# Norm spreads and rotary rotations in the projection phase: second PSUM pair for the key spreads, rotations delayed by one group

A Trainium2 kernel in raw Bass, reviewed for correctness before it was run.

## The reference

~~~python
import jax, jax.numpy as jnp
from jax import lax
import numpy as np
D_MODEL = 1024
BATCH = 1
SEQ = 512
DEPTH = 1
DEC_BATCH = 8
DEC_SEQ = 4
PAST_LEN = 2048
PAGE_SIZE = 128
H_A = 8
NOPE_DIM = 64
ROPE_DIM = 32
V_DIM = 64
Q_LORA = 768
KV_LORA = 256
MLA_THETA = 10000.0
H_B = 8
HD_B = 64
ROT_B = HD_B // 4
ROPE_THETA = 500000.0
DILATIONS = ((128, 1), (512, 4), (2048, 16))
WIN_MAX = 2048
BAND_BLOCK = 128
Q_BLOCK = 128
D_FF = -(-8 * D_MODEL // (3 * 256)) * 256
PLE_DIM = 256
EPS = 1e-6
NEG_INF = -1e30
B_WIDTH = H_B * HD_B
_A_END = Q_LORA + KV_LORA + ROPE_DIM
SPLIT_POINTS = (Q_LORA, Q_LORA + KV_LORA, _A_END, _A_END + B_WIDTH, _A_END + 2 * B_WIDTH)
IN_WIDTH = _A_END + 3 * B_WIDTH
MIX_WIDTH = H_A * V_DIM + H_B * HD_B
kernel_name = 'hybrid_mla_dilated_swa_decoder_step'
def rmsnorm(x, g):
    xf = x.astype(jnp.float32)
    y = xf * lax.rsqrt(jnp.mean(xf * xf, axis=-1, keepdims=True) + EPS)
    return (y * g.astype(jnp.float32)).astype(x.dtype)
def rope(x, pos, theta):
    half = x.shape[-1] // 2
    inv = theta ** (-jnp.arange(half, dtype=jnp.float32) / half)
    ang = pos.astype(jnp.float32)[:, None] * inv[None, :]
    cos, sin = jnp.cos(ang), jnp.sin(ang)
    if x.ndim == 4:
        cos, sin = cos[:, None], sin[:, None]
    xf = x.astype(jnp.float32)
    x1, x2 = xf[..., :half], xf[..., half:]
    return jnp.concatenate([x1 * cos - x2 * sin, x2 * cos + x1 * sin], axis=-1).astype(x.dtype)
def partial_rope(x, pos):
    return jnp.concatenate([rope(x[..., :ROT_B], pos, ROPE_THETA), x[..., ROT_B:]], axis=-1)
def softmax_stats(s):
    m = jnp.max(s, axis=-1, keepdims=True)
    e = jnp.exp(s - m)
    den = jnp.sum(e, axis=-1, keepdims=True)
    return e / den, (m + jnp.log(den))[..., 0]
def project_mixers(h, pos, lw):
    lead = h.shape[:-1]
    a = rmsnorm(h, lw['g_attn'])
    cq, ckv, kr, qs, ks, vs = jnp.split(a @ lw['w_in'], SPLIT_POINTS, axis=-1)
    q = (rmsnorm(cq, lw['g_qa']) @ lw['w_qb']).reshape(*lead, H_A, NOPE_DIM + ROPE_DIM)
    q_nope = rmsnorm(q[..., :NOPE_DIM], lw['g_qn'])
    q_rope = rope(rmsnorm(q[..., NOPE_DIM:], lw['g_qr']), pos, MLA_THETA)
    latent = rmsnorm(ckv, lw['g_kva'])
    k_rope = rope(rmsnorm(kr, lw['g_kr']), pos, MLA_THETA)
    qs = partial_rope(rmsnorm(qs.reshape(*lead, H_B, HD_B), lw['g_qs']), pos)
    ks = partial_rope(rmsnorm(ks.reshape(*lead, H_B, HD_B), lw['g_ks']), pos)
    vs = vs.reshape(*lead, H_B, HD_B)
    return q_nope, q_rope, latent, k_rope, qs, ks, vs
def decompress(latent, lw):
    kv = (latent @ lw['w_kvb']).reshape(*latent.shape[:-1], H_A, NOPE_DIM + V_DIM)
    return rmsnorm(kv[..., :NOPE_DIM], lw['g_kn']), kv[..., NOPE_DIM:]
def mla_prompt(q_nope, q_rope, latent, k_rope, lw):
    B, S = q_nope.shape[:2]
    k_nope, v = decompress(latent, lw)
    scale = (NOPE_DIM + ROPE_DIM) ** -0.5
    nq = S // Q_BLOCK
    qn_b = q_nope.reshape(B, nq, Q_BLOCK, H_A, NOPE_DIM).transpose(1, 0, 2, 3, 4)
    qr_b = q_rope.reshape(B, nq, Q_BLOCK, H_A, ROPE_DIM).transpose(1, 0, 2, 3, 4)
    kpos = jnp.arange(S)
    def block(args):
        qn, qr, i = args
        s = (jnp.einsum('bqhd,bkhd->bhqk', qn, k_nope)
             + jnp.einsum('bqhr,bkr->bhqk', qr, k_rope)).astype(jnp.float32) * scale
        qpos = i * Q_BLOCK + jnp.arange(Q_BLOCK)
        s = jnp.where(kpos[None, :] <= qpos[:, None], s, NEG_INF)
        p, _ = softmax_stats(s)
        return jnp.einsum('bhqk,bkhd->bqhd', p.astype(v.dtype), v)
    o = lax.map(block, (qn_b, qr_b, jnp.arange(nq)))
    return o.transpose(1, 0, 2, 3, 4).reshape(B, S, H_A * V_DIM)
def mla_sample(q_nope, q_rope, lat_new, kr_new, cache_latent, cache_krope, layer, page_table, lw):
    DB, DS = q_nope.shape[:2]
    past = page_table.shape[1] * PAGE_SIZE
    scale = (NOPE_DIM + ROPE_DIM) ** -0.5
    mask = jnp.arange(past + DS)[None, :] <= past + jnp.arange(DS)[:, None]
    def one(args):
        pt, qn, qr, lat_n, kr_n = args
        lat = jnp.concatenate([cache_latent[layer, pt].reshape(past, KV_LORA).astype(lat_n.dtype), lat_n], 0)
        kr = jnp.concatenate([cache_krope[layer, pt].reshape(past, ROPE_DIM).astype(kr_n.dtype), kr_n], 0)
        k_nope, v = decompress(lat, lw)
        s = (jnp.einsum('qhd,khd->hqk', qn, k_nope)
             + jnp.einsum('qhr,kr->hqk', qr, kr)).astype(jnp.float32) * scale
        s = jnp.where(mask[None], s, NEG_INF)
        p, _ = softmax_stats(s)
        return jnp.einsum('hqk,khd->qhd', p.astype(v.dtype), v)
    o = lax.map(one, (page_table, q_nope, q_rope, lat_new, kr_new))
    return o.reshape(DB, DS, H_A * V_DIM)
def merge_dilations(outs, lses):
    w = jax.nn.softmax(jnp.stack(lses, 0), axis=0)
    o = jnp.einsum('gbsh,gbshd->bshd', w, jnp.stack(outs, 0).astype(jnp.float32))
    return o.astype(outs[0].dtype)
def dilated_prompt_one(q, k, v, d, steps):
    B, S, H, Dh = q.shape
    M = S // d
    nb = -(-M // BAND_BLOCK)
    Mp = nb * BAND_BLOCK
    n = B * d
    def to_strided(x):
        x = x.reshape(B, M, d, H, Dh).transpose(0, 2, 1, 3, 4).reshape(n, M, H, Dh)
        return jnp.pad(x, ((0, 0), (0, Mp - M), (0, 0), (0, 0)))
    def to_band(x):
        x = jnp.pad(x, ((0, 0), (BAND_BLOCK, 0), (0, 0), (0, 0))).reshape(n, nb + 1, BAND_BLOCK, H, Dh)
        return jnp.concatenate([x[:, :-1], x[:, 1:]], axis=2)
    qb = to_strided(q).reshape(n, nb, BAND_BLOCK, H, Dh)
    kb = to_band(to_strided(k))
    vb = to_band(to_strided(v))
    s = jnp.einsum('nbqhd,nbkhd->nbhqk', qb, kb).astype(jnp.float32) * (Dh ** -0.5)
    qi = jnp.arange(BAND_BLOCK)[:, None]
    ki = jnp.arange(2 * BAND_BLOCK)[None, :]
    dist = qi + BAND_BLOCK - ki
    kidx = jnp.arange(nb)[:, None, None] * BAND_BLOCK + ki[None] - BAND_BLOCK
    valid = (dist >= 0) & (dist <= steps) & (kidx >= 0)
    s = jnp.where(valid[None, :, None], s, NEG_INF)
    p, lse = softmax_stats(s)
    o = jnp.einsum('nbhqk,nbkhd->nbqhd', p.astype(vb.dtype), vb).reshape(n, Mp, H, Dh)[:, :M]
    o = o.reshape(B, d, M, H, Dh).transpose(0, 2, 1, 3, 4).reshape(B, S, H, Dh)
    lse = lse.transpose(0, 1, 3, 2).reshape(n, Mp, H)[:, :M]
    lse = lse.reshape(B, d, M, H).transpose(0, 2, 1, 3).reshape(B, S, H)
    return o, lse
def dilated_prompt(q, k, v):
    outs, lses = [], []
    for window, d in DILATIONS:
        o, lse = dilated_prompt_one(q, k, v, d, window // d)
        outs.append(o)
        lses.append(lse)
    return merge_dilations(outs, lses)
def dilated_sample(q, k_new, v_new, k_buf, v_buf):
    DS = q.shape[1]
    L = k_buf.shape[1]
    K = jnp.concatenate([k_buf.astype(k_new.dtype), k_new], axis=1)
    V = jnp.concatenate([v_buf.astype(v_new.dtype), v_new], axis=1)
    outs, lses = [], []
    for window, d in DILATIONS:
        steps = window // d
        idx = L + jnp.arange(DS)[:, None] - d * jnp.arange(steps + 1)[None, :]
        valid = idx >= 0
        idx_c = jnp.clip(idx, 0)
        kg = K[:, idx_c]
        vg = V[:, idx_c]
        s = jnp.einsum('bqhd,bqnhd->bhqn', q, kg).astype(jnp.float32) * (HD_B ** -0.5)
        s = jnp.where(valid[None, None], s, NEG_INF)
        p, lse = softmax_stats(s)
        outs.append(jnp.einsum('bhqn,bqnhd->bqhd', p.astype(vg.dtype), vg))
        lses.append(lse.transpose(0, 2, 1))
    keep = min(WIN_MAX, L + DS)
    return merge_dilations(outs, lses), K[:, -keep:], V[:, -keep:]
def layer_tail(h, o_a, o_b, p_l, lw):
    lead = h.shape[:-1]
    mixed = jnp.concatenate([rmsnorm(o_a, lw['g_oa']),
                             rmsnorm(o_b.reshape(*lead, B_WIDTH), lw['g_ob'])], axis=-1)
    h = h + mixed @ lw['w_o']
    f = rmsnorm(h, lw['g_ffn'])
    h = h + (jax.nn.silu(f @ lw['w_gate']) * (f @ lw['w_up'])) @ lw['w_down']
    gate = jax.nn.sigmoid(rmsnorm(h, lw['g_ple']) @ lw['w_ple_gate'] + lw['b_ple_gate'])
    return h + gate * (p_l @ lw['w_ple_proj'])
def setup_inputs(seed: int = 0) -> dict:
    key = jax.random.key(seed)
    keys = list(jax.random.split(key, 40))
    f32 = jnp.float32
    def nrm(shape, scale=1.0):
        return jax.random.normal(keys.pop(), shape, f32) * scale
    def gain(n):
        return 1.0 + 0.05 * jax.random.normal(keys.pop(), (DEPTH, n), f32)
    def dense(i, o):
        return nrm((DEPTH, i, o), i ** -0.5)
    n_pages = PAST_LEN // PAGE_SIZE
    n_used = DEC_BATCH * n_pages
    n_pool = n_used + max(1, n_used // 4)
    win_buf = min(WIN_MAX, PAST_LEN)
    page_table = jax.random.permutation(keys.pop(), n_pool)[:n_used].reshape(DEC_BATCH, n_pages).astype(jnp.int32)
    return {
        'x_prompt': nrm((BATCH, SEQ, D_MODEL)),
        'x_sample': nrm((DEC_BATCH, DEC_SEQ, D_MODEL)),
        'cache_latent': nrm((DEPTH, n_pool, PAGE_SIZE, KV_LORA)),
        'cache_krope': nrm((DEPTH, n_pool, PAGE_SIZE, ROPE_DIM)),
        'cache_swa_k': nrm((DEPTH, DEC_BATCH, win_buf, H_B, HD_B)),
        'cache_swa_v': nrm((DEPTH, DEC_BATCH, win_buf, H_B, HD_B)),
        'page_table': page_table,
        'p_prompt': nrm((DEPTH, BATCH, SEQ, PLE_DIM)),
        'p_sample': nrm((DEPTH, DEC_BATCH, DEC_SEQ, PLE_DIM)),
        'g_attn': gain(D_MODEL),
        'w_in': dense(D_MODEL, IN_WIDTH),
        'g_qa': gain(Q_LORA),
        'w_qb': dense(Q_LORA, H_A * (NOPE_DIM + ROPE_DIM)),
        'g_kva': gain(KV_LORA),
        'w_kvb': dense(KV_LORA, H_A * (NOPE_DIM + V_DIM)),
        'g_qn': gain(NOPE_DIM),
        'g_qr': gain(ROPE_DIM),
        'g_kn': gain(NOPE_DIM),
        'g_kr': gain(ROPE_DIM),
        'g_qs': gain(HD_B),
        'g_ks': gain(HD_B),
        'g_oa': gain(H_A * V_DIM),
        'g_ob': gain(B_WIDTH),
        'w_o': dense(MIX_WIDTH, D_MODEL),
        'g_ffn': gain(D_MODEL),
        'w_gate': dense(D_MODEL, D_FF),
        'w_up': dense(D_MODEL, D_FF),
        'w_down': dense(D_FF, D_MODEL),
        'g_ple': gain(D_MODEL),
        'w_ple_gate': dense(D_MODEL, D_MODEL),
        'b_ple_gate': nrm((DEPTH, D_MODEL), 0.02),
        'w_ple_proj': dense(PLE_DIM, D_MODEL),
    }
def reference(x_prompt, x_sample, cache_latent, cache_krope, cache_swa_k, cache_swa_v, page_table,
              p_prompt, p_sample, g_attn, w_in, g_qa, w_qb, g_kva, w_kvb, g_qn, g_qr, g_kn, g_kr,
              g_qs, g_ks, g_oa, g_ob, w_o, g_ffn, w_gate, w_up, w_down, g_ple, w_ple_gate,
              b_ple_gate, w_ple_proj):
    past = page_table.shape[1] * PAGE_SIZE
    pos_p = jnp.arange(x_prompt.shape[1])
    pos_s = past + jnp.arange(x_sample.shape[1])
    hp, hs = x_prompt, x_sample
    lat_p, kr_p, swk_p, swv_p = [], [], [], []
    lat_s, kr_s, swk_s, swv_s = [], [], [], []
    for l in range(DEPTH):
        lw = {'g_attn': g_attn[l], 'w_in': w_in[l], 'g_qa': g_qa[l], 'w_qb': w_qb[l],
              'g_kva': g_kva[l], 'w_kvb': w_kvb[l], 'g_qn': g_qn[l], 'g_qr': g_qr[l],
              'g_kn': g_kn[l], 'g_kr': g_kr[l], 'g_qs': g_qs[l], 'g_ks': g_ks[l],
              'g_oa': g_oa[l], 'g_ob': g_ob[l], 'w_o': w_o[l], 'g_ffn': g_ffn[l],
              'w_gate': w_gate[l], 'w_up': w_up[l], 'w_down': w_down[l], 'g_ple': g_ple[l],
              'w_ple_gate': w_ple_gate[l], 'b_ple_gate': b_ple_gate[l], 'w_ple_proj': w_ple_proj[l]}
        qn, qr, lat, kr, qs, ks, vs = project_mixers(hp, pos_p, lw)
        o_a = mla_prompt(qn, qr, lat, kr, lw)
        o_b = dilated_prompt(qs, ks, vs)
        keep = min(WIN_MAX, ks.shape[1])
        lat_p.append(lat)
        kr_p.append(kr)
        swk_p.append(ks[:, -keep:])
        swv_p.append(vs[:, -keep:])
        hp = layer_tail(hp, o_a, o_b, p_prompt[l], lw)
        qn, qr, lat, kr, qs, ks, vs = project_mixers(hs, pos_s, lw)
        o_a = mla_sample(qn, qr, lat, kr, cache_latent, cache_krope, l, page_table, lw)
        o_b, k_buf, v_buf = dilated_sample(qs, ks, vs, cache_swa_k[l], cache_swa_v[l])
        lat_s.append(lat)
        kr_s.append(kr)
        swk_s.append(k_buf)
        swv_s.append(v_buf)
        hs = layer_tail(hs, o_a, o_b, p_sample[l], lw)
    return (hp, hs, jnp.stack(lat_p), jnp.stack(kr_p), jnp.stack(swk_p), jnp.stack(swv_p),
            jnp.stack(lat_s), jnp.stack(kr_s), jnp.stack(swk_s), jnp.stack(swv_s))
_drawn_inputs = setup_inputs
def setup_inputs(seed=0):
    import zlib
    import numpy as np
    out = dict(_drawn_inputs(seed))
    spreads = {}
    factors = {'g_qr': 5.034, 'g_kn': 2.971, 'g_ple': 8.0, 'b_ple_gate': 52.78}
    for name, (base, spread) in spreads.items():
        noise = np.random.default_rng([zlib.crc32(name.encode()), seed]).standard_normal(out[name].shape)
        drawn = base * np.exp(spread * noise) if base else spread * noise
        out[name] = __import__('jax').numpy.asarray(drawn.astype(out[name].dtype))
    for name, factor in factors.items():
        out[name] = (out[name] * factor).astype(out[name].dtype)
    return out
~~~

## The kernel before

This version passed the check below.

Parts that the change does not touch are left out, as marked.

~~~python
from contextlib import ExitStack
import concourse.bass as bass
from concourse import mybir
F32 = mybir.dt.float32
F32R = mybir.dt.float32r
I32 = mybir.dt.int32
ACT = mybir.ActivationFunctionType
ALU = mybir.AluOpType
AX = mybir.AxisListType
ADD_ALL = bass.bass_isa.ReduceOp.add
MAX_ALL = bass.bass_isa.ReduceOp.max
P = 128
D = 1024
KD = D // P
NP_ = 512
NB, NQ = 8, 4
NS = NB * NQ
T = NP_ + NS
HT = T // 2
H = 8
NOPE, ROPE, HQ = 64, 32, 96
QL, KVL = 768, 256
KQ, KC = QL // P, KVL // P
DFF = 2816
KF = DFF // P
HD = 64
HP = H // 2
PAST, PAGE = 2048, 128
NPG = PAST // PAGE
POOL = 160
PLE = 256
EPS = 1e-6
NEG = -1e30
SC_A = HQ ** -0.5
SC_B = HD ** -0.5
NIN = 21
NU = 17
U_CQ, U_LAT, U_KR, U_QS, U_KS = 0, 6, 8, 9, 13
HALVES = (12, 10)
SLOT = HALVES[0] * P
REC = 512
STR = (PAST - REC) // 16
NKW = 896 + NS
LOOP_LINKS = 9
NT_W = 9
PR = 8
C_ONE, C_RS, C_RQ, C_ID, C_Z = (i * P for i in range(5))
C_MA = 5 * P
Z_64, Z_96, Z_CQ, Z_LAT = (C_Z + 32 * i for i in range(4))
C_MB = C_MA + 512
C_CS = C_MB + 512
C_SS = C_CS + T
C_CQ = C_SS + T
C_SQ = C_CQ + T
C_MN = C_SQ + T
C_MW = C_MN + NB * 32
C_MX = C_MW + 896
NC_ = C_MX + NB * 32
C_W, W_ROW = C_MW, 32
G_ATT, G_FFN, G_PLE, B_PLE, G_QA, G_KVA, G_Q, G_K, G_QS, G_KS, G_OA, G_OB, G_EPS, NG = (
    0, 8, 16, 24, 32, 38, 40, 41, 42, 43, 44, 48, 52, 53)
W_IN, W_QB = 0, NIN
W_O = W_QB + H
W_GU = W_O + KD
W_DN = W_GU + 2 * HALVES[0]
W_GU2 = W_DN + KD
W_DN2 = W_GU2 + 2 * HALVES[1]
W_PL = W_DN2 + KD
def build(nc, x, cst, gains, win, wqb, wk, wv, wkt, wo, wgu, wdn, wdn2, wpl, plt, pgt, pgk, pgl, ck, cv, pt,
          y, o_lat, o_kr, o_ks, o_vs, o_ck, o_cv):
    with ExitStack() as ctx:
        place = [-(-nc.sbuf_base // 32) * 32]
        def at(name, shape, off, dt=F32):
            return nc.alloc_sbuf_tensor_at(name, shape, dt, offset=off)
        def room(cols):
            off = place[0]
            place[0] = off + -(-cols * 4 // 32) * 32
            assert place[0] <= nc.sbuf_usable_end, place[0]
            return off
        def sb(name, shape, dt=F32):
            n = 1
            for x in shape[1:]:
                n *= x
            return at(name, shape, room(n), dt)
        def sem(name):
            return ctx.enter_context(nc.semaphore(name))
# ... lines 87 to 93 left out
        QT = big[:, NU * T:].rearrange("p (t n) -> p t n", n=T)
# ... lines 95 to 102 left out
        KT = kv1[:, :].rearrange("p (t n) -> p t n", n=T)
# ... lines 104 to 117 left out
        C = sb("C", [P, NC_])
        G = sb("G", [P, NG])
# ... lines 120 to 122 left out
        R = sb("R", [P, 2, T])
# ... lines 124 to 130 left out
        S = sq[:, :, :].rearrange("p a n -> p (a n)")[:, 0:544].rearrange("p (t c) -> p t c", c=32)
        E = sq[:, :, :].rearrange("p a n -> p (a n)")[:, 544:1088].rearrange("p (t c) -> p t c", c=32)
# ... lines 133 to 156 left out
        ps = [ctx.enter_context(nc.psum_tensor(f"ps{i}", [P, 2, 512], F32)) for i in range(4)]
# ... lines 158 to 166 left out
        n_rc, n_bc = sem("norm_reciprocal"), sem("norm_spread")
        n_sq, n_squ, n_rt, n_out, n_rot, n_nc, n_rope = (sem(n) for n in (
            "norm_sq", "norm_summed", "norm_root", "norm_out", "rot_mm", "rope_cos", "rope_out"))
        vs_mm, vs_ev, in_ev, qb_ev, k_mm, k_ev, v_mm, v_ev = (sem(n) for n in (
# ... lines 171 to 177 left out
        p_set, p_qg, p_ab, p_all = (sem(n) for n in ("prep_zero", "prep_qg", "prep_absorb_mm", "prep_all"))
        q_st, k_raw, k_sq, k_ss, r_used, m_sc, m_cp, w_sc = (sem(n) for n in (
            "queries_staged", "kraw_mm", "kraw_sq", "kraw_ssq", "page_used", "mla_scores", "mla_scores_cp",
            "swa_scores"))
        k_rt, m_mx, m_ar, m_sub, m_e, m_es, m_pv, m_o = (sem(n) for n in (
            "key_root", "mla_max", "mla_allmax", "mla_shifted", "mla_exp", "mla_expsum", "mla_pv", "mla_out"))
        w_nm, w_e, w_t, w_tc, w_pv, w_on, w_tt, w_o, m_on, m_tt = (sem(n) for n in (
            "swa_negmax", "swa_exp", "swa_turned", "swa_turned_sb", "swa_pv", "swa_normed", "swa_out_turned", "swa_out",
            "mla_normed", "mla_out_turned"))
        pg_in = [sem(f"page_in{i}") for i in range(PR)]
        pl_in, ck_in, cv_in = sem("pages_in"), sem("ck_in"), sem("cv_in")
        passed, passed_v, passed_t = sem("pool_passed"), sem("dve_passed"), sem("pe_passed")
        oa_mm, oa_ev = sem("oa_mm"), sem("oa_ev")
        wo_ev, gu_act, pl_act, pl_mul = (sem(n) for n in ("wo_ev", "silu", "ple_gate", "ple_gated"))
        gu_ev, dn_ev, pl_ev = ([sem(f"{n}{j}") for j in range(2)] for n in ("gateup_ev", "down_ev", "ple_ev"))
        out_c, out_s, out_y = sem("copies_out"), sem("states_out"), sem("y_out")
        def cm(off, rows=slice(0, P), n=P):
            return C[rows, off:off + n]
        FULL, LO, MID = slice(0, P), slice(0, HQ), slice(NOPE, HQ)
        groups = []
        def group(tiles, rows, gain, n=None, z=None, w=T, rope=None, split=None):
            groups.append(dict(src=tiles, dst=tiles, rows=rows, n=n, gain=gain, z=z, w=w, rope=rope, split=split))
            return len(groups) - 1
        a_split = (aHi, aLo)
        g_x = group([hT[:, k, :] for k in range(KD)], FULL, G_ATT, D, split=a_split)
        g_cq = group([uT[:, k, :] for k in range(KQ)], FULL, G_QA, z=Z_CQ)
        g_lat = group([uT[:, U_LAT + k, :] for k in range(KC)], FULL, G_KVA, z=Z_LAT)
        g_kr = group([uT[MID, U_KR, :]], MID, G_K, z=Z_96, rope=(C_RQ, C_CQ, C_SQ))
        g_qs = [group([uT[:, U_QS + i, :]], FULL, G_QS, z=Z_64, rope=(C_RS, C_CS, C_SS)) for i in range(HP)]
        g_ks = [group([uT[:, U_KS + i, :]], FULL, G_KS, z=Z_64, rope=(C_RS, C_CS, C_SS)) for i in range(HP)]
        g_qh = [group([QT[LO, h, :]], LO, G_Q, z=Z_96, rope=(C_RQ, C_CQ, C_SQ)) for h in range(H)]
        LOW = slice(0, NOPE)
        g_kh = [group([KT[LOW, h, 0:NP_]], LOW, G_K, z=Z_96, w=NP_) for h in range(H)]
        g_oa = group([aT[:, k, :] for k in range(HP)], FULL, G_OA, H * HD, split=a_split)
        g_ob = group([aT[:, HP + k, :] for k in range(HP)], FULL, G_OB, H * HD, split=(aHi[:, HP:KD, :], aLo[:, HP:KD, :]))
        g_f = group([hT[:, k, :] for k in range(KD)], FULL, G_FFN, D, split=a_split)
        g_p = group([hT[:, k, :] for k in range(KD)], FULL, G_PLE, D, split=a_split)
        packs = [[g_x], [g_cq, g_lat, g_kr], g_qs + g_ks, g_qh, g_kh, [g_oa], [g_ob], [g_f], [g_p]]
        P_X, P_IN, P_S, P_QH, P_KH, P_OA, P_OB, P_F, P_P = range(len(packs))
        pack_of = {g: (p, t) for p, gs in enumerate(packs) for t, g in enumerate(gs)}
        tiles_before = [sum(len(g["src"]) for g in groups[:i]) for i in range(len(groups) + 1)]
        ropes_before = [sum(g["rope"] is not None for g in groups[:i]) for i in range(len(groups) + 1)]
        splits_before = [sum(len(g["src"]) for g in groups[:i] if g["split"]) for i in range(len(groups) + 1)]
        spreads_before = [sum(g["z"] is not None for g in groups[:i]) for i in range(len(groups) + 1)]
        def sum_rows(p):
            return slice(0, P) if groups[packs[p][0]]["z"] is None else slice(W_ROW, W_ROW + 2 * len(packs[p]))
        def norm_squares(g):
            q = groups[g]
            rows, w = q["rows"], q["w"]
            for j, src in enumerate(q["src"]):
                k = tiles_before[g] + j
                if k >= 2:
                    nc.scalar.wait_ge(n_squ, k - 1)
                nc.scalar.activation(sq[rows, k % 2, 0:w], src, ACT.Square).then_inc(n_sq, 1)
        def norm_root(p):
            g, w, rows = packs[p][-1], groups[packs[p][-1]]["w"], sum_rows(p)
            nc.scalar.wait_ge(n_squ, tiles_before[g + 1])
            if p >= 2:
                nc.scalar.wait_ge(n_out, packs[p - 1][0])
            scale = 1.0 / groups[g]["n"] if groups[g]["n"] else 1.0
            nc.scalar.activation(R[rows, p % 2, 0:w].rearrange("p (a n) -> p a n", a=2),
                                 ps[2][rows, :, 0:w // 2], ACT.Sqrt, scale=scale,
                                 bias=G[rows, G_EPS:G_EPS + 1]).then_inc(n_rt, 1)
        def act_hi(g):
            q = groups[g]
            for j in range(len(q["src"])):
                k = splits_before[g] + j
                nc.scalar.wait_ge(n_tmp, k + 1)
                nc.scalar.activation(q["split"][0][:, j, :], tmp[:, k % 2, :], ACT.Copy).then_inc(n_hi, 1)
        def act_norm_split(p, between=None):
            norm_squares(packs[p][0])
            norm_root(p)
            if between:
                between()
            act_hi(packs[p][0])
        def dve_lo(g, j):
            q = groups[g]
            k = splits_before[g] + j
            nc.vector.wait_ge(n_hi, k + 1)
            nc.vector.tensor_tensor(q["split"][1][:, j, :], tmp[:, k % 2, :], q["split"][0][:, j, :].bitcast(F32),
                                    ALU.subtract).then_inc(n_lo, 1)
        def act_weight(u, width, i=0):
            nc.scalar.wait_ge(w_in_[u % 2], i * 8 + 16 * (u // 2 + 1))
            if u >= 2:
                nc.scalar.wait_ge(w_used, i + (u - 1))
            nc.scalar.activation(wHi[:, u % 2, 0:width], ring[:, u % 2, 0:width], ACT.Copy).then_inc(w_hi, 1)
        def dve_weight(u, width, i=0):
            nc.vector.wait_ge(w_hi, i + (u + 1))
            nc.vector.tensor_tensor(wLo[:, u % 2, 0:width], ring[:, u % 2, 0:width], wHi[:, u % 2, 0:width].bitcast(F32),
                                    ALU.subtract).then_inc(w_lo, 1)
        def pe_norm(g):
            q, (p, t) = groups[g], pack_of[g]
            rows, hw, out = q["rows"], q["w"] // 2, sum_rows(p)
            if t == 0 and p >= 1:
                nc.tensor.wait_ge(n_rt, p)
            ones = C[rows, C_ONE:C_ONE + P] if q["z"] is None else C[rows, q["z"] + 15 - 2 * t:q["z"] + 15 - 2 * t + out.stop - out.start]
            for j in range(len(q["src"])):
                k = tiles_before[g] + j
                nc.tensor.wait_ge(n_sq, k + 1)
                for a in range(2):
                    last = nc.tensor.matmul(ps[2][out, a, 0:hw], ones, sq[rows, k % 2, a * hw:(a + 1) * hw],
                                            start=(j == 0 and t == 0), stop=(j == len(q["src"]) - 1 and g == packs[p][-1]))
                last.then_inc(n_squ, 1)
        def pe_spread(g):
            q, (p, t) = groups[g], pack_of[g]
            rows, hw, src = q["rows"], q["w"] // 2, sum_rows(p)
            nc.tensor.wait_ge(n_rc, p + 1)
            if t >= 1:
                nc.tensor.wait_ge(n_out, g)
            for a in range(2):
                last = nc.tensor.matmul(ps[3][rows, a, 0:hw], C[src, C_W + t * P + rows.start:C_W + t * P + rows.stop],
                                        R[src, p % 2, a * hw:(a + 1) * hw], start=True, stop=True)
            last.then_inc(n_bc, 1)
        def pe_rot(g):
            q = groups[g]
            rows, w, i = q["rows"], q["w"], ropes_before[g]
            nc.tensor.wait_ge(n_out, g + 1)
            if i >= 1:
                nc.tensor.wait_ge(n_rope, i)
            for a in range(2):
                last = nc.tensor.matmul(ps[1][rows, a, 0:HT], C[rows, q["rope"][0] + rows.start:q["rope"][0] + rows.stop],
                                        q["dst"][0][:, a * HT:(a + 1) * HT], start=True, stop=True)
            last.then_inc(n_rot, 1)
        def pool_cos(g):
            q = groups[g]
            rows, i = q["rows"], ropes_before[g]
            nc.gpsimd.wait_ge(n_out, g + 1)
            if i >= 1:
                nc.gpsimd.wait_ge(n_rope, i)
            nc.gpsimd.tensor_tensor(tmp[rows, 0, :], q["dst"][0], C[rows, q["rope"][1]:q["rope"][1] + T],
                                    ALU.mult).then_inc(n_nc, 1)
        chain = dict(base=0, n=0)
        def link(ins):
            chain["n"] += 1
            ins.then_inc(dve, 1)
            nc.vector.wait_ge(dve, chain["base"] + chain["n"])
        def dve_recip(p):
            rows, w = sum_rows(p), groups[packs[p][0]]["w"]
            nc.vector.wait_ge(n_rt, p + 1)
            nc.vector.reciprocal(R[rows, p % 2, 0:w], R[rows, p % 2, 0:w]).then_inc(n_rc, 1)
        def dve_scale(g, between=None):
            q, p = groups[g], pack_of[g][0]
            rows, w = q["rows"], q["w"]
            halves = lambda x: x.rearrange("p (a n) -> p a n", a=2)
            if q["z"] is None:
                nc.vector.wait_ge(n_rc, p + 1)
            else:
                nc.vector.wait_ge(n_bc, spreads_before[g] + 1)
            for j, (src, dst) in enumerate(zip(q["src"], q["dst"])):
                gc = q["gain"] + (j if len(q["src"]) > 1 else 0)
                if q["split"]:
                    k = splits_before[g] + j
                    if k >= 2:
                        nc.vector.wait_ge(n_lo, k - 1)
                    nc.vector.scalar_tensor_tensor(out=tmp[:, k % 2, :], in0=src, scalar=G[rows, gc:gc + 1], in1=R[rows, p % 2, 0:w],
                                                   op0=ALU.mult, op1=ALU.mult).then_inc(n_tmp, 1)
                    if j == 1 and between:
                        between()
                    if j >= 1:
                        dve_lo(g, j - 1)
                    continue
                last = nc.vector.scalar_tensor_tensor(out=halves(dst), in0=halves(src), scalar=G[rows, gc:gc + 1], in1=ps[3][rows, :, 0:w // 2],
                                                      op0=ALU.mult, op1=ALU.mult)
            if q["split"]:
                dve_lo(g, len(q["src"]) - 1)
                nc.vector.wait_ge(n_lo, splits_before[g + 1])
                nc.vector.sem_inc(n_out, 1)
            else:
                last.then_inc(n_out, 1)
        def dve_rope(g):
            q = groups[g]
            rows, i = q["rows"], ropes_before[g]
            nc.vector.wait_ge(n_rot, i + 1)
            link(nc.vector.tensor_tensor(tmp[rows, 1, :].rearrange("p (a n) -> p a n", a=2), ps[1][rows, :, 0:HT],
                                         C[rows, q["rope"][2]:q["rope"][2] + T].rearrange("p (a n) -> p a n", a=2),
                                         ALU.mult))
            nc.vector.wait_ge(n_nc, i + 1)
            nc.vector.tensor_tensor(q["dst"][0], tmp[rows, 0, :], tmp[rows, 1, :], ALU.add).then_inc(n_rope, 1)
        def dve_norm_split(p, between=None):
            dve_recip(p)
            dve_scale(packs[p][0], between)
        def mm3(u, cols, pair, rows, x, i=0, k0=0, nk=KD, kw=P, step=0, parts=None):
            if i is not None:
                nc.tensor.wait_ge(w_lo, i + (u + 1))
            hi, lo = wHi[:, u % 2, :], wLo[:, u % 2, :]
            for k in range(nk):
                if step:
                    nc.tensor.wait_ge(parts or n_lo, step + k)
                c = slice((k0 + k) * kw, (k0 + k) * kw + cols)
                for z, (w, xx) in enumerate(((hi, x[0]), (hi, x[1]), (lo, x[0]))):
                    for a in range(2):
                        ins = nc.tensor.matmul(pair[rows, a, 0:HT], w[:, c], xx[:, k, a * HT:(a + 1) * HT],
                                               start=(k == 0 and z == 0), stop=(k == nk - 1 and z == 2))
            return ins
        def sp_weight(u, src, i=0):
            if u >= 2:
                nc.sync.wait_ge(w_lo, i + (u - 1))
            nc.sync.dma_start(ring[:, u % 2, 0:src.shape[-1]], src).then_inc(w_in_[u % 2], 16)
        def sp_weight_loop(u0, n, src):
            pairs = src.rearrange("(f j) p n -> j f p n", j=2)
            with nc.sync.Fori(0, n // 2) as f:
                for j in range(2):
                    sp_weight(u0 + j, pairs[j, bass.ds(f, 1), :, :].rearrange("a p n -> p (a n)"), f * 2)
        units = [(h, i) for h in range(2 * H) for i in range(4)]
        def heads(h):
            if h < H:
                return QT[LO, h, :], KT[LO, h, :], vA
            r = slice((h % 2) * HD, (h % 2) * HD + HD)
            c = (h - H) // 2
            return uT[r, U_QS + c, :], uT[r, U_KS + c, :], vB
        W_WIDE, QB_WIDE, PL_WIDE = KD * P, KQ * HQ, (KD + 2) * P
        DN_WIDE = tuple(n * P for n in HALVES)
        block = ctx.enter_context(nc.Block())
        @block.sync
        def _(sp):
# ... lines 393 to 410 left out
            with sp.Fori(0, NB) as b:
                page = []
                def load_page_T(t):
                    src = bass.ds(page[t], 1)
                    sp.dma_start(pgT[:, t % PR, :], pgt[src, :, :].rearrange("a p n -> p (a n)")).then_inc(pg_in[t % PR], 16)
                    sp.dma_start(pgR[MID, t % PR, :], pgk[src, :, :].rearrange("a p n -> p (a n)")).then_inc(pg_in[t % PR], 16)
                sp.wait_ge(w_sc, b)
                sp.wait_ge(out_s, 80)
# ... lines 419 to 448 left out
        def _(pool):
            HALF = (PAST - NQ) // 2
# ... lines 451 to 461 left out
            pool_cos(g_kr)
            for g in packs[P_S]:
                pool_cos(g)
            for g in g_qh:
                pool_cos(g)
            pool.wait_ge(n_rope, 1 + len(packs[P_S]))
            pool.dma_start(o_lat, uT[:, U_LAT:U_LAT + KC, :]).then_inc(out_s, 16)
            pool.dma_start(o_kr, uT[MID, U_KR, :]).then_inc(out_s, 16)
# ... lines 470 to 499 left out
        def _(act):
# ... lines 501 to 504 left out
            def in_copy(m):
                act.wait_ge(w_used, W_IN + m + 1)
                rows = MID if m == U_KR else FULL
                dst = uT[rows, m, :] if m < NU else QT[:, m - NU, :]
                act.activation(dst.rearrange("p (a n) -> p a n", a=2), ps[m % 2][rows, :, 0:HT], ACT.Copy).then_inc(in_ev, 1)
                act_weight(m + 2, W_WIDE if m + 2 < NIN else QB_WIDE)
            for m in range(U_QS + 2):
                in_copy(m)
            act.wait_ge(in_ev, U_QS)
            for g in packs[P_IN]:
                norm_squares(g)
            norm_root(P_IN)
            for m in range(U_QS + 2, NIN):
                in_copy(m)
            for k in range(KQ):
                act.wait_ge(n_out, g_cq + 1)
                act.activation(aHi[:, k, :], uT[:, k, :], ACT.Copy).then_inc(cq_hi, 1)
            for t in range(5):
                act.wait_ge(vs_mm, t + 1)
                act.activation(vB[:, t, :] if t < 4 else vNew[:, :], ps[1][0:P if t < 4 else NS, t % 2, :], ACT.Copy).then_inc(vs_ev, 1)
            for h in range(H):
                norm_squares(packs[P_S][h])
                act.wait_ge(w_used, W_QB + h + 1)
                act.activation(QT[LO, h, :].rearrange("p (a n) -> p a n", a=2), ps[0][LO, :, 0:HT], ACT.Copy).then_inc(qb_ev, 1)
                if h + 2 < H:
                    act_weight(W_QB + h + 2, QB_WIDE)
            norm_root(P_S)
            for h in range(H):
                act.wait_ge(qb_ev, h + 1)
                norm_squares(g_qh[h])
            norm_root(P_QH)
            act.wait_ge(w_used, W_QB + H)
# ... lines 537 to 539 left out
            for h in range(H):
                act.wait_ge(k_ev, h + 1)
                norm_squares(g_kh[h])
            norm_root(P_KH)
            for t in range(4):
                act.wait_ge(v_mm, t + 1)
# ... lines 546 to 610 left out
            def act_ffn(w0, wd, tiles, width, before, after):
                def gate_up(f, j, nxt):
# ... lines 613 to 618 left out
                    act.wait_ge(h_tmp, f * 2 + (before + j + 1))
                    dst = hidHi[:, bass.ds(f * 2 + j, 1), :].rearrange("p a n -> p (a n)")
                    act.activation(dst, sq[:, j, :], ACT.Copy).then_inc(h_hi, 1)
                with act.Fori(0, tiles // 2 - 1) as f:
                    for j in range(2):
# ... lines 624 to 649 left out
            for j in range(2):
                act_ple(KD - 2, j, False)
        @block.tensor
        def _(pe):
            mm = nc.tensor.matmul
            pe.wait_ge(s_c, 16)
            pe_norm(g_x)
            def in_tile(m):
                if m >= 2:
                    pe.wait_ge(in_ev, m - 1)
                cols, rows = (HQ, LO) if m == U_KR else (P, FULL)
                mm3(W_IN + m, cols, ps[m % 2], rows, a_split, step=1 if m == 0 else 0).then_inc(w_used, 1)
            for m in range(U_QS + 2):
                in_tile(m)
            for g in packs[P_IN]:
                pe_norm(g)
            for m in range(U_QS + 2, NIN):
                in_tile(m)
                if m - U_QS - 4 == 0:
                    pe.wait_ge(s_c2, 16)
                if m - U_QS - 4 in range(3):
                    pe_spread(packs[P_IN][m - U_QS - 4])
            pe.wait_ge(in_ev, NIN)
            for t in range(5):
                n = P if t < 4 else NS
                if t >= 2:
                    pe.wait_ge(vs_ev, t - 1)
                for c in range(HP):
                    last = pe.transpose(ps[1][0:n, t % 2, c * P:(c + 1) * P], QT[:, c, t * P:t * P + n], cm(C_ID))
                last.then_inc(vs_mm, 1)
            pe.wait_ge(vs_ev, 5)
            pe.wait_ge(s_c2, 16)
            pe_rot(g_kr)
            for h in range(H):
                if h:
                    pe.wait_ge(qb_ev, h)
                mm3(W_QB + h, HQ, ps[0], LO, a_split, nk=KQ, kw=HQ, step=0 if h else 1, parts=cq_lo).then_inc(w_used, 1)
                pe_norm(packs[P_S][h])
            for g in g_qh:
                pe_norm(g)
            pe.wait_ge(s_wk, 32)
            pe.wait_ge(qb_ev, H)
            for h in range(H):
                pe_spread(packs[P_S][h])
                if h >= 2:
                    pe.wait_ge(k_ev, h - 1)
                for k in range(KC):
                    last = mm(ps[0][LOW, h % 2, :], wK[:, k, h * NOPE:(h + 1) * NOPE], uT[:, U_LAT + k, 0:NP_],
                              start=(k == 0), stop=(k == KC - 1))
                last.then_inc(k_mm, 1)
                pe_rot(packs[P_S][h])
            for h in range(H):
                pe_spread(g_qh[h])
                pe_norm(g_kh[h])
                pe_rot(g_qh[h])
            for t in range(5):
                pe.wait_ge(k_ev, H) if t < 2 else pe.wait_ge(v_ev, t - 1)
                n = P if t < 4 else NS
                for k in range(KC):
                    last = mm(ps[0][0:n, t % 2, :], uT[:, U_LAT + k, t * P:t * P + n], (wV if t < 4 else wK)[:, k, :],
                              start=(k == 0), stop=(k == KC - 1))
                last.then_inc(v_mm, 1)
            pe.wait_ge(v_ev, 4)
            for k in range(KC):
                last = pe.transpose(ps[0][0:NS, 1, k * P:(k + 1) * P], uT[:, U_LAT + k, NP_:T], cm(C_ID))
            last.then_inc(tn_mm, 1)
            for g in g_kh:
                pe_spread(g)
            pe.wait_ge(kr_b, 1)
            pe.wait_ge(n_rope, ropes_before[-1])
            pe.wait_ge(n_out, g_kh[-1] + 1)
            pe.wait_ge(tn_ev, 1)
            pe.wait_ge(kn_sq, 1)
            for n in range(len(units) + 5):
                if n < len(units):
                    h, i = units[n]
                    q, k, _v = heads(h)
                    if n >= 2:
                        pe.wait_ge(a_sm, n - 1)
                    mm(ps[0][:, n % 2, 0:(i + 1) * P], q[:, i * P:(i + 1) * P], k[:, 0:(i + 1) * P],
                       start=True, stop=True).then_inc(a_s, 1)
                if n >= 3 and n - 3 < len(units):
                    m = n - 3
                    h, i = units[m]
                    pe.wait_ge(a_p, m + 1)
                    if m >= 2:
                        pe.wait_ge(a_tc, m - 1)
                    for j in range(i + 1):
                        last = pe.transpose(ps[1][:, m % 2, j * P:(j + 1) * P], pr[:, m % 4, j * P:(j + 1) * P], cm(C_ID))
                    last.then_inc(a_t, 1)
                if n >= 5:
                    m = n - 5
                    h, i = units[m]
                    _q, _k, v = heads(h)
                    pe.wait_ge(a_tc, m + 1)
                    if i == 0 and h % 2 == 0 and h >= 4:
                        pe.wait_ge(a_o, h // 2 - 1)
                    r = slice((h % 2) * HD, (h % 2) * HD + HD)
                    for j in range(i + 1):
# ... lines 749 to 861 left out
                    for j in range(2):
                        pe.wait_ge(dn_ev[j], m + (KD // 2 if before else 0))
                        if j == 0:
                            pe.wait_ge(gu_ev[1], (before + tiles) // 2)
                        mm3(wd + j, P, ps[j], FULL, (hidHi, hidLo), i=m * 2, nk=tiles).then_inc(w_used, 1)
            pe_ffn(W_GU, W_DN, HALVES[0], 0)
            pe.wait_ge(dn_ev[0], KD // 2)
            pe.wait_ge(dn_ev[1], KD // 2)
            pe_ffn(W_GU2, W_DN2, HALVES[1], HALVES[0])
            pe_norm(g_p)
            pe.wait_ge(pl_lo, 1)
            def ple(m, j, step=0):
                pe.wait_ge(pl_ev[j], m)
                mm3(W_PL + j, P, ps[2 * j], FULL, a_split, i=m * 2, step=step)
                mm3(W_PL + j, P, ps[2 * j + 1], FULL, (plHi, plLo), i=None, k0=KD, nk=2).then_inc(w_used, 1)
            ple(0, 0, splits_before[g_p] + 1)
            ple(0, 1)
            with pe.Fori(1, KD // 2) as m:
                for j in range(2):
                    ple(m, j)
        @block.vector
        def _(v):
            v.wait_ge(s_x, 16)
            v.wait_ge(s_g, 16)
            v.wait_ge(s_c, 16)
            dve_norm_split(P_X, lambda: (dve_weight(0, W_WIDE), dve_weight(1, W_WIDE)))
            def in_weight(m):
                dve_weight(m + 2, W_WIDE if m + 2 < NIN else QB_WIDE)
            for m in range(U_QS + 2):
                in_weight(m)
            dve_recip(P_IN)
            for m in range(U_QS + 2, NIN):
                in_weight(m)
                if m - U_QS - 3 in range(3):
                    dve_scale(packs[P_IN][m - U_QS - 3])
            v.wait_ge(w_used, NIN)
            for k in range(KQ):
                v.wait_ge(cq_hi, k + 1)
                v.tensor_tensor(aLo[:, k, :], uT[:, k, :], aHi[:, k, :].bitcast(F32), ALU.subtract).then_inc(cq_lo, 1)
            v.wait_ge(s_c2, 16)
            dve_rope(g_kr)
            for u in range(2, H):
                dve_weight(W_QB + u, QB_WIDE)
            dve_recip(P_S)
            for h in range(H):
                dve_scale(packs[P_S][h])
                dve_rope(packs[P_S][h])
                if h == 0:
                    dve_recip(P_QH)
            v.wait_ge(n_rope, 1)
            v.wait_ge(w_used, W_QB + H)
            v.tensor_copy(KT[MID, :, 0:NP_], uT[MID, U_KR:U_KR + 1, 0:NP_].broadcast_to([ROPE, H, NP_])).then_inc(kr_b, 1)
            for h in range(H):
                dve_scale(g_qh[h])
                dve_rope(g_qh[h])
            dve_recip(P_KH)
            for g in g_kh:
                dve_scale(g)
            v.wait_ge(kn_sq, 1)
            v.tensor_reduce(rkN[:, :], tmp[0:NS, 0, 0:512].rearrange("p (h d) -> p h d", h=H), AX.X, ALU.add).then_inc(kn_ss, 1)
            v.wait_ge(k_rt, 1)
            link(v.reciprocal(rkN[:, :], rkN[:, :]))
            for n in range(len(units) + 5):
                if n >= 2 and n - 2 < len(units):
                    m = n - 2
                    k = m % 4
                    w = (units[m][1] + 1) * P
                    v.wait_ge(a_e, m + 1)
                    link(v.reciprocal(st[:, 12 + k:13 + k], st[:, 4 + k:5 + k]))
                    v.tensor_scalar(pr[:, k, 0:w], pr[:, k, 0:w], st[:, 12 + k:13 + k], None, ALU.mult).then_inc(a_p, 1)
                if n < len(units):
                    h, i = units[n]
                    w = (i + 1) * P
                    k = n % 4
                    mask = (C_MA if h < H else C_MB) + (3 - i) * P
                    v.wait_ge(a_s, n + 1)
                    if n >= 4:
                        v.wait_ge(a_t, n - 3)
                    v.tensor_tensor_reduce(pr[:, k, 0:w], ps[0][:, n % 2, 0:w], C[:, mask:mask + w],
                                           SC_A if h < H else SC_B, NEG * 4, ALU.add, ALU.max,
                                           st[:, 8 + k:9 + k]).then_inc(a_sm, 1)
                    v.wait_ge(a_sm, n + 1)
                    v.tensor_scalar(st[:, k:k + 1], st[:, 8 + k:9 + k], -1.0, None, ALU.mult).then_inc(a_nm, 1)
                if n >= 5:
                    h, i = units[n - 5]
                    if i == 3 and h % 2 == 1:
                        c = h // 2
                        v.wait_ge(a_pv, n - 4)
                        v.tensor_copy(aT[:, c, 0:NP_], ps[2][:, c % 2, :]).then_inc(a_o, 1)
            v.wait_ge(n_rope, ropes_before[-1])
            v.tensor_scalar(qg[:, :, :], QT[LOW, :, NP_:T], G[LOW, G_K:G_K + 1], None, ALU.mult).then_inc(p_qg, 1)
            link(v.memset(S, NEG))
            link(v.memset(qw[:, :], 0.0))
            link(v.memset(qwAll, 0.0))
            link(v.tensor_copy(qrAll[MID, :, :].rearrange("p b (h q) -> p h b q", h=H),
                               QT[MID, :, NP_:T].rearrange("p h (b q) -> p h b q", q=NQ)))
            for z in range(2):
                r = slice(z * HD, (z + 1) * HD)
                link(v.tensor_copy(qwAll[r, :, :].rearrange("p b (c z q) -> p c z b q", c=HP, z=2)[:, :, z],
# ... lines 961 to 967 left out
            with v.Fori(0, NB) as b:
# ... lines 969 to 976 left out
                v.sem_inc(passed_v, 1)
                for j, (out, src, mask) in enumerate((
                        (Sw[:, 384:896], ps[2][0:NS, 0, :], C[0:NS, C_MW + 384:C_MW + 896]),
                        (Sw[:, 0:384], ps[2][0:NS, 1, 0:384], C[0:NS, C_MW:C_MW + 384]),
                        (Sw[:, 896:NKW], ps[2][0:NS, 1, 384:416], mNew[:, :]))):
                    last = v.tensor_tensor_reduce(out, src, mask, SC_B, NEG * 4, ALU.add, ALU.max, sm[:, j:j + 1])
                link(last)
                link(v.tensor_reduce(sm[:, 7:8], sm[:, 0:3], AX.X, ALU.max))
# ... lines 985 to 1094 left out
def constants():
# ... lines 1096 to 1102 left out
    c[:, Z_LAT + 15:Z_LAT + 17] = 1 / KVL
    c[W_ROW:W_ROW + 16, C_W:C_W + H * P] = np.arange(16)[:, None] == np.arange(H * P)[None] // 64
    c[:, C_ID:C_ID + P] = np.eye(P)
    pos = np.concatenate([np.arange(NP_), np.tile(PAST + np.arange(NQ), NB)]).astype(np.float32)
# ... lines 1107 to 1119 left out
    def multiplicity(dist):
        n = sum((dist >= 0) & (dist <= w) & (dist % d == 0) for w, d in ((128, 1), (512, 4), (2048, 16)))
        return np.where(n > 0, np.log(np.maximum(n, 1)) / SC_B, NEG)
    for blk in range(4):
        dist = (3 - blk) * P + i[:, None] - i[None]
# ... lines 1125 to 1129 left out
    c[:NS, C_MW:C_MW + 896] = np.tile(multiplicity(PAST + q[:, None] - key[None]), (H, 1))
    for b in range(NB):
# ... lines 1132 to 1136 left out
        c[:NS, C_MN + b * 32:C_MN + (b + 1) * 32] = np.tile(np.where(same & (dist >= 0), 0, NEG), (1, H))
        c[:NS, C_MX + b * 32:C_MX + (b + 1) * 32] = np.tile(np.where(same_t, multiplicity(dist_t), NEG), (H, 1))
    return c
def kernel(**inputs):
    import numpy as np
# ... lines 1142 to 1144 left out
    def tiles(w, width, start=0):
        k = w.shape[0] // P
        return w[:, start:start + width].reshape(k, P, width).transpose(1, 0, 2).reshape(P, k * width)
    def feat(x):
        return x.T.reshape(-1, P, x.shape[0]).transpose(1, 0, 2)
    w_in, w_kvb = a["w_in"][0], a["w_kvb"][0].reshape(KVL, H, 2, NOPE)
    a_end = QL + KVL + ROPE
# ... lines 1152 to 1196 left out
    args = [nc.dram_tensor(f"in_{k}", v.shape, mybir.dt.from_np(v.dtype), kind="ExternalInput").ap() for k, v in arr.items()]
    args += [nc.dram_tensor(f"out_{k}", s, F32, kind="ExternalOutput").ap() for k, s in outs.items()]
# ... lines 1199 to 1201 left out
    def rows(x, width):
        x = x.reshape(width, T).T
        return x[:NP_], x[NP_:]
    yp, ys = rows(o["y"], D)
    lp, ls = rows(o["o_lat"].transpose(1, 0, 2), KVL)
# ... lines 1207 to 1211 left out
    swk = np.concatenate([kold, ss.reshape(NB, NQ, 512)], 1)
    return (yp.reshape(1, NP_, D), ys.reshape(NB, NQ, D), lp.reshape(1, 1, NP_, KVL), kp.reshape(1, 1, NP_, ROPE),
            sp.reshape(1, 1, NP_, H, HD), o["o_vs"].reshape(1, 1, NP_, H, HD), ls.reshape(1, NB, NQ, KVL),
            ks.reshape(1, NB, NQ, ROPE), swk.reshape(1, NB, PAST, H, HD), o["o_cv"].reshape(1, NB, PAST, H, HD))
~~~

## The change

The change aims to keep TensorE and VectorE from waiting on each other in the query and key norm phase. The spread of the inverse norms for the prompt MLA keys alternates between `ps[3]` and `ps[2]`, so one group can be spread while the previous one is scaled. The rotary rotation of each sliding-window query/key group and each MLA query group moves one step later on both engines, so the next group's spread and scale run while the earlier group is rotated. Arithmetic and semaphore totals are unchanged.

~~~diff
--- before.py
+++ after.py
@@ -218,8 +218,11 @@
         tiles_before = [sum(len(g["src"]) for g in groups[:i]) for i in range(len(groups) + 1)]
         ropes_before = [sum(g["rope"] is not None for g in groups[:i]) for i in range(len(groups) + 1)]
         splits_before = [sum(len(g["src"]) for g in groups[:i] if g["split"]) for i in range(len(groups) + 1)]
         spreads_before = [sum(g["z"] is not None for g in groups[:i]) for i in range(len(groups) + 1)]
+        def spread_pair(g):
+            p, t = pack_of[g]
+            return ps[3 - t % 2] if p == P_KH else ps[3]
         def sum_rows(p):
             return slice(0, P) if groups[packs[p][0]]["z"] is None else slice(W_ROW, W_ROW + 2 * len(packs[p]))
         def norm_squares(g):
             q = groups[g]
@@ -281,12 +284,13 @@
         def pe_spread(g):
             q, (p, t) = groups[g], pack_of[g]
             rows, hw, src = q["rows"], q["w"] // 2, sum_rows(p)
             nc.tensor.wait_ge(n_rc, p + 1)
-            if t >= 1:
-                nc.tensor.wait_ge(n_out, g)
+            two = p == P_KH
+            if t >= 1 + two:
+                nc.tensor.wait_ge(n_out, g - two)
             for a in range(2):
-                last = nc.tensor.matmul(ps[3][rows, a, 0:hw], C[src, C_W + t * P + rows.start:C_W + t * P + rows.stop],
+                last = nc.tensor.matmul(spread_pair(g)[rows, a, 0:hw], C[src, C_W + t * P + rows.start:C_W + t * P + rows.stop],
                                         R[src, p % 2, a * hw:(a + 1) * hw], start=True, stop=True)
             last.then_inc(n_bc, 1)
         def pe_rot(g):
             q = groups[g]
@@ -335,9 +339,9 @@
                         between()
                     if j >= 1:
                         dve_lo(g, j - 1)
                     continue
-                last = nc.vector.scalar_tensor_tensor(out=halves(dst), in0=halves(src), scalar=G[rows, gc:gc + 1], in1=ps[3][rows, :, 0:w // 2],
+                last = nc.vector.scalar_tensor_tensor(out=halves(dst), in0=halves(src), scalar=G[rows, gc:gc + 1], in1=spread_pair(g)[rows, :, 0:w // 2],
                                                       op0=ALU.mult, op1=ALU.mult)
             if q["split"]:
                 dve_lo(g, len(q["src"]) - 1)
                 nc.vector.wait_ge(n_lo, splits_before[g + 1])
@@ -696,13 +700,15 @@
                 for k in range(KC):
                     last = mm(ps[0][LOW, h % 2, :], wK[:, k, h * NOPE:(h + 1) * NOPE], uT[:, U_LAT + k, 0:NP_],
                               start=(k == 0), stop=(k == KC - 1))
                 last.then_inc(k_mm, 1)
-                pe_rot(packs[P_S][h])
+                if h:
+                    pe_rot(packs[P_S][h - 1])
             for h in range(H):
                 pe_spread(g_qh[h])
                 pe_norm(g_kh[h])
-                pe_rot(g_qh[h])
+                pe_rot((packs[P_S] + g_qh)[H + h - 1])
+            pe_rot(g_qh[-1])
             for t in range(5):
                 pe.wait_ge(k_ev, H) if t < 2 else pe.wait_ge(v_ev, t - 1)
                 n = P if t < 4 else NS
                 for k in range(KC):
@@ -902,19 +908,22 @@
             dve_rope(g_kr)
             for u in range(2, H):
                 dve_weight(W_QB + u, QB_WIDE)
             dve_recip(P_S)
+            turned = packs[P_S] + g_qh
             for h in range(H):
-                dve_scale(packs[P_S][h])
-                dve_rope(packs[P_S][h])
-                if h == 0:
+                dve_scale(turned[h])
+                if h:
+                    dve_rope(turned[h - 1])
+                if h == 1:
                     dve_recip(P_QH)
             v.wait_ge(n_rope, 1)
             v.wait_ge(w_used, W_QB + H)
             v.tensor_copy(KT[MID, :, 0:NP_], uT[MID, U_KR:U_KR + 1, 0:NP_].broadcast_to([ROPE, H, NP_])).then_inc(kr_b, 1)
             for h in range(H):
                 dve_scale(g_qh[h])
-                dve_rope(g_qh[h])
+                dve_rope(turned[H + h - 1])
+            dve_rope(g_qh[-1])
             dve_recip(P_KH)
             for g in g_kh:
                 dve_scale(g)
             v.wait_ge(kn_sq, 1)
~~~

## The check

The check is the build for the chip, then a run in the instruction-level simulator with its race detector on. The run must end, and the outputs must be finite and agree with the reference within bounds. The ways it can end:

A. it passes
B. a data race: two accesses to the same memory (SBUF, PSUM or DRAM) that nothing orders, a PSUM bank conflict among them
C. a semaphore race: a wait that different increments can meet, or an increment or clear that is not ordered with a wait and can change what the wait sees
D. deadlock or hang: instructions wait on each other for ever, whether the build finds the cycle, the simulator stops, or the run times out
E. NaN or inf turns up in an output or on the way
F. wrong values: finite, but they differ from the reference by more than the check allows
G. a read of memory that was never written or still holds another tile's data, or an access out of bounds
H. the build refuses the kernel: no space, an operand or instruction that the hardware rules do not allow, or a check of the builder such as low-precision accumulation
I. the chip stops the program with an error

## The review, before the run

**Numbering.** The groups are `g_kr`=3, `packs[P_S]`=4..11, `g_qh`=12..19 and `g_kh`=20..27. Scaling group g brings `n_out` to g+1. Rope indices are 0 for `g_kr`, 1..8 for P_S and 9..16 for `g_qh`.

**`ps[2]` as second pair for P_KH: safe.**
- Its earlier content is the P_KH sums, read by ACT in `norm_root`. The spread waits `n_rc` >= 5, which follows `n_rt` >= 5.
- For t >= 2 the wait is `n_out >= g - 1`, so group g-2, the last user of that pair, has been scaled.
- `spread_pair(g)` serves both engines, so writer and reader agree.
- The prompt attention's later output into `ps[2]` follows `pe.wait_ge(n_out, g_kh[-1] + 1)`.
- The first P_KH spread into `ps[3]` comes after `pe_rot(g_qh[-1])`, which waits `n_out` >= 20. All query scales have read `ps[3]` by then.

**`ps[1]` and `tmp` under delayed ropes: safe.**
- `pe_rot` and `pool_cos` still wait for the previous `n_rope`.
- PE, Pool and DVE all visit the ropes in order 0..16, so the `n_rot`, `n_nc` and `n_rope` counts match.
- The two back-to-back ropes at the end are ordered through `n_rope` to PE and back through `n_rot`.

**Deadlock: none found.**
- DVE's scale h needs spread h, which PE issues before rotation h-1. Rope h-1 needs that rotation, and nothing between them closes a cycle.
- `dve_recip(P_QH)` at h == 1 needs only ACT's root, whose sums PE issued before the loop.

**`R`: safe.** `norm_root(P_KH)` waits `n_out` >= 12, so every P_S spread has read its half.

**`ps[3]` between P_S and P_QH: least trusted.** `pe_spread` waits on `n_out` only under `if t >= 1 + two:`. The first group of a pack therefore gets only `n_rc >= p + 1`. For `g_qh[0]` that is `n_rc` >= 4, given by `dve_recip(P_QH)`, which DVE runs at h == 1, long before the last P_S scale.

In the old code the missing order came from elsewhere. PE issued `pe_rot(packs[P_S][7])` at the end of h = 7, and that waits `n_out` >= 12, meaning group 11 has been scaled. Only then did PE reach `pe_spread(g_qh[0])`.

In the new code the h = 7 trip ends with `pe_rot(packs[P_S][h - 1])`, which is group 10. Its waits are `n_out` >= 11 and `n_rope` >= 7. DVE runs scale(10), rope(9), scale(11), rope(10). Rope(9) has index 6 and brings `n_rope` to 7, so both waits are met before scale(11) has run.

The only other wait in that trip is `k_ev` >= 6. It comes from evacuating the key products and carries no knowledge of scale(11). The rotation that waits `n_out` >= 12 is now issued after `pe_spread(g_qh[0])` and `pe_norm(g_kh[0])`.

So PE may write `ps[3][0:96, :, 0:272]` for `g_qh[0]` while DVE still reads `ps[3][0:128, :, 0:272]` in scale(11). Banks, partitions and columns are all shared. The Trainium skill's PSUM page says a TensorE write beside a VectorE read in one bank and quadrant is a collision that the chip does not arbitrate.

Timing may often hide it, because DVE's scale and PE's two rotation matmuls start at about the same moment. No semaphore orders the pair, though, and a race detector that follows waits should report it. If the overwrite lands first, the last sliding-window key group gets the wrong norms.

The P_IN to P_S boundary is covered by `pe_rot(g_kr)`, and the P_QH to P_KH boundary by `pe_rot(g_qh[-1])`. Only this boundary lost its cover. A wait for `n_out` >= g at t == 0 of P_QH would close it.

**Shapes and numerics: unchanged.** Both pairs are `[P, 2, 512]` fp32, and every spread uses `start=True`, so no stale accumulation is read.

A 0.09, B 0.84, C 0.02, D 0.02, E 0.005, F 0.015, G 0.005, H 0.003, I 0.002

Forecast: B.

## The result

The version failed with a data race.

~~~text
PsumBankConflict: PSUM bank conflict (core 0): PE WRITE(ps3) and the earlier DVE READ(ps3) both use PSUM bank 6, partitions 0-31, and nothing orders them: the earlier instruction is DVE instruction #86 and engine PE is only synchronized with DVE instructions through #85. Two engines may not access one 2048-byte PSUM bank within the same 32-partition quadrant at the same time, reads included and whether or not their bytes overlap (here partitions 0-127 on DVE and 0-95 on PE): the bank is one single-ported RAM per partition and the hardware does not arbitrate. On trn2 the NEFF runs to completion and NRT reports TRAINIUM_NC_ERROR_TYPE_PSUM_COLLISION (NRT_EXEC_COMPLETED_WITH_ERR, code 1004), a colliding read can return corrupted data and a colliding Activation or DVE write is mostly dropped; measured for every pairing of a PE write, an Activation read or write and a DVE read or write in one block, clean across quadrants and across banks. Order the two with a semaphore wait, or put them on different banks. (neuron-cc's scheduler fences such pairs, in a pass concourse does not run; Tile serializes the accesses to each PSUM bank.)
Prior Instruction I-6805 : DVE TensorScalarPtr wait:S[norm_spread]>=11 out=[dt.float32@big_53_set+8704:[[13600, 128], [1, 544]]] in=[dt.float32@big_53_set+8704:[[13600, 128], [1, 544]], dt.float32@G_66_set+43:[[53, 128], [1, 1]], dt.float32@ps3_set:[[1024, 128], [512, 2], [1, 272]]] op0=AluOpType.mult reverse0=False op1=AluOpType.mult reverse1=False apply_transpose=False is_tensor_scalar_addr=False is_scalar_tensor_tensor=True is_tensor_tensor_scan=False negate_second_output=False  update:S[norm_out]++1
Current Instruction I-3788 :  PE Matmult wait:S[norm_reciprocal]>=4 out=[dt.float32@ps3_set:[[1024, 96], [1, 272]]] in=[dt.float32@R_70_set+35360:[[1088, 16], [1, 272]], dt.float32@C_65_set+172032:[[5248, 16], [1, 96]]] start_tensor_calc=True stop_tensor_calc=True tile_size=(32, 128) tile_position=(32, 0) 
~~~

## The repair

A later version passed the same check. Against the failing version:

~~~diff
--- before.py
+++ after.py
@@ -279,21 +279,19 @@
                 nc.tensor.wait_ge(n_sq, k + 1)
                 for a in range(2):
                     last = nc.tensor.matmul(ps[2][out, a, 0:hw], ones, sq[rows, k % 2, a * hw:(a + 1) * hw],
                                             start=(j == 0 and t == 0), stop=(j == len(q["src"]) - 1 and g == packs[p][-1]))
                 last.then_inc(n_squ, 1)
         def pe_spread(g):
             q, (p, t) = groups[g], pack_of[g]
             rows, hw, src = q["rows"], q["w"] // 2, sum_rows(p)
             nc.tensor.wait_ge(n_rc, p + 1)
-            two = p == P_KH
-            if t >= 1 + two:
-                nc.tensor.wait_ge(n_out, g - two)
+            nc.tensor.wait_ge(n_out, g - (p == P_KH and t > 0))
             for a in range(2):
                 last = nc.tensor.matmul(spread_pair(g)[rows, a, 0:hw], C[src, C_W + t * P + rows.start:C_W + t * P + rows.stop],
                                         R[src, p % 2, a * hw:(a + 1) * hw], start=True, stop=True)
             last.then_inc(n_bc, 1)
         def pe_rot(g):
             q = groups[g]
             rows, w, i = q["rows"], q["w"], ropes_before[g]
             nc.tensor.wait_ge(n_out, g + 1)
             if i >= 1:
~~~

## Why

**The fault.** `pe_spread` waits for earlier scales only inside a pack: `if t >= 1 + two:` guards `nc.tensor.wait_ge(n_out, g - two)`. The first group of each pack gets only `nc.tensor.wait_ge(n_rc, p + 1)`. At t = 0 that wait orders the write of `ps[3]` after the previous pack's last read if DVE runs `dve_recip(p)` after that read. For P_QH it does not: `dve_recip(P_QH)` runs at h == 1, before the later P_S scales.

The version that passed gave the first group no more than that either. The missing order came from `pe_rot(packs[P_S][h])`, the last call of trip h = 7. For group 11 it waits `n_out` >= 12, so PE reached `pe_spread(g_qh[0])` only after DVE had scaled group 11.

The change makes that call `pe_rot(packs[P_S][h - 1])`. At h = 7 it rotates group 10 and waits `n_out` >= 11 and `n_rope` >= 7. DVE runs scale(10), rope(9), scale(11), rope(10). Rope(9) has index 6, so its final add brings `n_rope` to 7 just before scale(11). The wait `n_rc` >= 4 is met by `dve_recip(P_QH)` at h == 1. PE may therefore start the query spread while scale(11) is still reading.

**The message fits in each field.**
- The prior DVE instruction waits `S[norm_spread]>=11`, which is `spreads_before[11] + 1`.
- Its output offset 8704 is 16 × 544, which is tile `U_KS + 3`. Its gain column 43 is `G_KS`. So it is scale(11).
- The PE matmul waits `S[norm_reciprocal]>=4`, which is p = 3.
- Its `R` offset 35360 is 32 × 1088 + 544: row `W_ROW`, half `p % 2` = 1.
- Its `C` offset 172032 is 32 × 5248 + 4096. Since `C_W` is 4096, t = 0. So it is the first spread of `g_qh[0]`.
- PE knows DVE through #85 and the reader is #86. This agrees with rope(9)'s add being the last thing PE learned of.

The order is absent on both `ps[3]` banks. The report names bank 6 because the a = 0 matmul comes first.

**The repair.** `nc.tensor.wait_ge(n_out, g - (p == P_KH and t > 0))` is now unconditional. For `g_qh[0]` it waits `n_out` >= 12. The twelfth increment is attached to scale(11) by `last.then_inc(n_out, 1)`, so the wait is a real order and cures the fault. It closes no cycle, because scale(11) and the DVE work before it need from PE the projection products, the sums, the spreads through group 11 and the rotations through group 9, among other things, all of which PE issued earlier.

The other effects of that line add nothing needed here:
- The first spread of P_S (`n_out` >= 4) was covered by `pe_rot(g_kr)`, and that of P_KH (`n_out` >= 20) by `pe_rot(g_qh[-1])`.
- The first spread of P_IN now waits `n_out` >= 1, and `ps[3]` had no earlier scale to protect.
- P_KH at t = 1 now waits `n_out` >= 20, which its t = 0 spread has just waited for.
- P_KH at t >= 2 still waits `g - 1`, as before.

Dropping the variable `two` only rewrites the condition. The delayed rotations and the use of `ps[2]` stay in the version that passes, so the check accepts the delay once the spread carries its own wait.

**Not settled.** No run shows whether the accesses overlap in time or whether a wrong value would have come out. The tool reports missing order. The cost of the new wait in time is not shown.

## On a chip

It could do harm: the Trainium skill's PSUM page says that a TensorE write beside a VectorE read of the same bank and quadrant is not arbitrated, that the run completes with status 1004 and that colliding reads mostly return wrong data. By the code, if the spread landed before scale(11) read `ps[3]`, the last sliding-window key tile would also be scaled by another group's norms on partitions 0–95. Whether the two overlap on a chip was not run.

## The review in hindsight

The forecast was right, and the place named as least trusted is the one in the message: scale(11) reading `ps[3]` against the first spread of `g_qh[0]`. The deciding step was to ask what order the moved rotation had carried. The review compared `n_out` >= 12 in the old h = 7 trip with `n_out` >= 11 and `n_rope` >= 7 in the new one, having noted that `dve_recip(P_QH)` gives `n_rc` >= 4 too early to help. The fix it proposed, a wait for `n_out` >= g at t == 0 of P_QH, is the effective part of the repair.

There is one small inaccuracy. "The only other wait in that trip is `k_ev` >= 6" leaves out the waits of `pe_spread(packs[P_S][7])` in the same trip, `n_rc` >= 3 and `n_out` >= 11. Neither is stronger than the waits already counted, so the conclusion stands.

## What to carry to other kernels

When a call is moved later in an engine's stream, list the waits it carried and ask which later instructions relied on them; a rotation here was also the only guard on another buffer at one pack boundary. Check the first group of each pack or loop separately, because a guard such as `if t >= 1` leaves the boundary with the previous pack to whatever happens to stand before it. Check that the routine that writes a shared PSUM bank stands behind waits from which the completion of the earlier accesses follows, directly or through another engine, for each other engine that uses the bank.
